# A change to a kernel

A Trainium2 kernel in raw Bass for eight cores. Each change is traced through the code before it is run; then its result is given, and at the end why.

## The inputs

From the reference program:

~~~python
D_MODEL = 1024
BATCH = 8
SEQ = 4096
DEPTH = 1
D_RNN = 1024
RNN_BLOCKS = 16
RNN_BLOCK_W = D_RNN // RNN_BLOCKS
CONV_W = 4
LRU_C = 8.0
N_Q_HEADS = 16
N_KV_HEADS = 4
GROUP = N_Q_HEADS // N_KV_HEADS
HEAD_DIM = 64
D_ATTN = N_Q_HEADS * HEAD_DIM
D_KV = N_KV_HEADS * HEAD_DIM
WINDOW = 128
BLOCK = 128
ALIBI_MAX_BIAS = 8.0
N_BRANCH = 2
EPS = 1e-6
SPLIT_SIZES = (D_RNN, D_RNN, D_ATTN, D_KV, D_KV, D_ATTN, N_BRANCH * D_MODEL)
D_IN = sum(SPLIT_SIZES)
SPLIT_POINTS = tuple(int(v) for v in np.cumsum(SPLIT_SIZES)[:-1])
def setup_inputs(seed: int = 0) -> dict:
    key = jax.random.key(seed)
    ks = jax.random.split(key, 16)
    f32 = jnp.float32
    x = jax.random.normal(ks[0], (BATCH, SEQ, D_MODEL), f32)
    pre_norm_g = 1.0 + 0.05 * jax.random.normal(ks[1], (DEPTH, D_MODEL), f32)
    w_in = jax.random.normal(ks[2], (DEPTH, D_MODEL, D_IN), f32) * D_MODEL ** -0.5
    b_gate = 0.01 * jax.random.normal(ks[3], (DEPTH, N_BRANCH * D_MODEL), f32)
    conv_w = jax.random.normal(ks[4], (DEPTH, CONV_W, D_RNN), f32) * CONV_W ** -0.5
    conv_b = 0.01 * jax.random.normal(ks[5], (DEPTH, D_RNN), f32)
    w_rg_a = jax.random.normal(ks[6], (DEPTH, RNN_BLOCKS, RNN_BLOCK_W, RNN_BLOCK_W), f32) * RNN_BLOCK_W ** -0.5
    b_rg_a = 0.01 * jax.random.normal(ks[7], (DEPTH, RNN_BLOCKS, RNN_BLOCK_W), f32)
    w_rg_x = jax.random.normal(ks[8], (DEPTH, RNN_BLOCKS, RNN_BLOCK_W, RNN_BLOCK_W), f32) * RNN_BLOCK_W ** -0.5
    b_rg_x = 0.01 * jax.random.normal(ks[9], (DEPTH, RNN_BLOCKS, RNN_BLOCK_W), f32)
    a0 = jax.random.uniform(ks[10], (DEPTH, D_RNN), f32, minval=0.9, maxval=0.999)
    a_base = a0 ** (1.0 / LRU_C)
    lru_lambda = jnp.log(a_base) - jnp.log1p(-a_base)
    attn_sinks = 0.5 * jax.random.normal(ks[11], (DEPTH, N_Q_HEADS), f32)
    w_rnn_out = jax.random.normal(ks[12], (DEPTH, D_RNN, D_MODEL), f32) * D_RNN ** -0.5
    w_attn_out = jax.random.normal(ks[13], (DEPTH, D_ATTN, D_MODEL), f32) * D_ATTN ** -0.5
    w_out = jax.random.normal(ks[14], (DEPTH, D_MODEL, D_MODEL), f32) * D_MODEL ** -0.5
    post_norm_g = 1.0 + 0.05 * jax.random.normal(ks[15], (DEPTH, D_MODEL), f32)
    return {"x": x, "pre_norm_g": pre_norm_g, "w_in": w_in, "b_gate": b_gate,
            "conv_w": conv_w, "conv_b": conv_b, "w_rg_a": w_rg_a, "b_rg_a": b_rg_a,
            "w_rg_x": w_rg_x, "b_rg_x": b_rg_x, "lru_lambda": lru_lambda,
            "attn_sinks": attn_sinks, "w_rnn_out": w_rnn_out, "w_attn_out": w_attn_out,
            "w_out": w_out, "post_norm_g": post_norm_g}
~~~

## The kernel

This version passes the check below. Parts that the changes do not touch are left out, as marked.

~~~python
import numpy as np
from contextlib import ExitStack
import concourse.bass as bass
import concourse.mybir as mybir
from concourse.bass_utils import run_bass_kernel_spmd
F32 = mybir.dt.float32
BF16 = mybir.dt.bfloat16
AF = mybir.ActivationFunctionType
ALU = mybir.AluOpType
D = 1024
T = 4096
TC = 512
# ... lines 13 to 24 left out
PV_QS = 80
PV_SINK = 88
PV_N = 104
SLOPES = [2.0 ** (-8.0 * (i + 1) / 16.0) for i in range(16)]
DC_HBA, DC_HBX, DC_HBG, DC_S, DC_HS, DC_NSINK = 0, 8, 16, 32, 40, 48
# ... lines 30 to 39 stand in the diff
def cast_of(piece):
    for i, (p0, p1) in enumerate(CASTS):
        if p0 <= piece < p1:
# ... lines 43 to 45 left out
def steps(nch):
    for tt in range(4):
        yield "Fs", 0, tt
    for tt in range(4):
        yield "Ft", 0, tt
    for n in range(nch + 1):
        rec, mer = n < nch, n > 0
        for i in range(8):
            if rec:
                yield "RX", n, i
# ... lines 56 to 83 left out
        fills = {
# ... lines 85 to 87 left out
            4: [[*nxt("Fs", 0)], [("AG", n, 4)], [("AG", n, 5)]],
            5: [[("AG", n, 6)], [("AG", n, 7)], [*out(2), *nxt("Fs", 1)]],
            6: [[*out(3)], [*nxt("Ft", 0), *nxt("Fs", 2)], [*nxt("Ft", 1), *nxt("Fs", 3)]],
            7: [[*out(4)], [*nxt("Ft", 2)], [*nxt("Ft", 3)]],
# ... lines 92 to 94 left out
        yield "K", n, 0
        yield "Q", n, 0
        yield "Q", n, 1
        yield "K", n, 1
        yield "GA", n, 7
        yield "S", n, 0
        yield "Q", n, 2
        yield "Q", n, 3
        yield "RS", n, 3
# ... lines 104 to 113 stand in the diff
            f = fills[u]
            if u < 8:
                yield "S", n, 2 * u
            yield "T", n, 2 * u - 2
            yield "T", n, 2 * u - 1
            yield from f[0]
# ... lines 120 to 131 stand in the diff
        yield "VP", n, 0
def ring_tiles(ph, ch, i):
    if ph == "GA":
        return [("ga", ch, i), ("gx", ch, i)]
    if ph == "ML":
# ... lines 137 to 163 stand in the diff
        return nc.dram_tensor(name, shape, F32, kind="ExternalInput").ap()
    x = inp("x", [T, D])
# ... lines 166 to 171 left out
    out = nc.dram_tensor("out", [T, D], F32, kind="ExternalOutput").ap()
    scr = nc.dram_tensor("scr", [NP, 128, 8, 256], BF16, kind="Internal").ap()
    sb = nc.alloc_sbuf_tensor
# ... lines 175 to 180 left out
    pv = sb("pv", [128, PV_N], F32)
    dc = sb("dc", [128, 64], F32)
    ident = sb("ident", [128, 128], BF16)
    identf = sb("identf", [128, 128], F32)
# ... lines 185 to 191 stand in the diff
    ygr = [sb("ygr%d" % i, [128, 8, TC], BF16) for i in range(2)]
    yga = sb("yga", [128, 8, TC], BF16)
    mrg = sb("mrg", [128, 8, TC], BF16)
    qT = sb("qT", [128, 8, TC], BF16)
# ... lines 196 to 205 stand in the diff
    cstate = sb("cstate", [128, 8, 4], F32)
    hstate = sb("hstate", [128, 8], F32)
    ssf = sb("ssf", [128, 4], F32)
    rstf = sb("rstf", [128, 4], F32)
# ... lines 210 to 222 stand in the diff
        return PTM[:, n % 2].rearrange("p a b -> p (a b)").bitcast(F32)[:, k * 512:(k + 1) * 512]
    def A(n):
        return AW[:, n % 4, :]
    def W(n):
        return AW[:, 4 + n % 4, :]
    order = list(steps(nch))
    ring = {}
    for ph, ch, i in order:
        for key in ring_tiles(ph, ch, i):
            t = len(ring)
# ... lines 233 to 246 stand in the diff
        S = {name: es.enter_context(nc.semaphore("s_" + name)) for name in SEMS}
        block = es.enter_context(nc.Block())
        def freed(key):
            return S["bank%d" % ring[key][1]]
        def wait_room(e, key):
            t, b, k = ring[key]
            if k:
                e.wait_ge(S["bank%d" % b], k)
        def wait_tile(e, key):
            e.wait_ge(S["tiles"], ring[key][0] + 1)
        def wait_read(e, key):
            t, b, k = ring[key]
            e.wait_ge(S["bank%d" % b], k + 1)
        @block.sync
        def _(e):
            e.dma_start(out=pv[:], in_=pvec).then_inc(S["ld_pv"], 16)
            issued = 0
            def load_x(ch, tt):
                N = ch * 4 + tt
                if N >= 2:
                    e.wait_ge(S["h"], N - 1)
# ... lines 268 to 279 stand in the diff
                            e.wait_ge(S["tiles"], last_tile[issued - NRING] + 1)
                        s = issued % NRING
                        e.dma_start(out=wring[s][:], in_=scr[uses[issued]]).then_inc(S["ws%d" % s], 16)
# ... lines 283 to 290 left out
                elif ph == "S" and i == 4 and ch + 1 < nch:
                    load_x(ch + 1, 0)
                    load_x(ch + 1, 1)
# ... lines 294 to 313 stand in the diff
                wait_room(e, key)
                for d in range(8):
# ... lines 316 to 322 stand in the diff
                        wait_read(e, ("Ft", ch, tt))
                project(("RX", ch, i), weights("RX", ch, i), i % 2, hT[ch % 2])
            def RG(ch, i):
                project(("RG", ch, i), weights("RG", ch, i), i % 2, hT[ch % 2])
            def K(ch, i):
                project(("K", ch, i), weights("K", ch, i), i, hT[ch % 2])
            def Q(ch, i):
                project(("Q", ch, i), weights("Q", ch, i), i % 2, hT[ch % 2])
            def V(ch, i):
                ws = weights("V", ch, i)
                wait_room(e, ("V", ch, i))
                for k in range(2):
                    t0 = (2 * i + k) * 128
                    for d in range(8):
                        ins = e.matmul(bank(("V", ch, i))[:, k * 256:(k + 1) * 256], lhsT=hT[ch % 2][:, d, t0:t0 + 128],
                                       rhs=ws[:, d, :], start=(d == 0), stop=(d == 7))
                ins.then_inc(S["tiles"], 1)
            def GA(ch, c):
# ... lines 341 to 346 left out
                e.matmul(bank(("ga", ch, c))[:], lhsT=wga[:, c, :], rhs=cvb[n % 2][:], start=True, stop=True).then_inc(S["tiles"], 1)
                wait_room(e, ("gx", ch, c))
                e.matmul(bank(("gx", ch, c))[:], lhsT=wgx[:, c, :], rhs=cvb[n % 2][:], start=True, stop=True).then_inc(S["tiles"], 1)
            def Sc(ch, k):
                u, h = k // 2, k % 2
                p, b = u // 4, u % 4
                H = ch * 16 + k
                wait_read(e, ("Q", ch, 4 * p + 2 * h))
                wait_read(e, ("Q", ch, 4 * p + 2 * h + 1))
                wait_read(e, ("K", ch, p))
                for r in range(2):
                    if H:
                        e.wait_ge(S["stt"], 4 * (H - 1) + 2 * r + 2)
                    pr = slice(r * 64, (r + 1) * 64)
                    for jj in range(2):
                        ins = e.matmul(SB[r][:, jj * 256:(jj + 1) * 256], lhsT=qT[pr, 4 * p + 2 * h + jj, b * 128:(b + 1) * 128],
                                       rhs=kbuf[p][pr, b * 128:b * 128 + 256], start=True, stop=True)
# ... lines 364 to 370 stand in the diff
                    for kb in range(2):
                        c0 = ((i // 2 * 2 + kb) * 2 + i % 2) * 128
                        ins = e.transpose(bb[:, c0:c0 + 128], P(H)[:, i, kb * 128:(kb + 1) * 128], ident[:])
                ins.then_inc(S["tiles"], 1)
            def PV(ch, u):
                p, b = u // 4, u % 4
                if u == 0:
                    wait_read(e, ("V", ch, 0))
                    wait_read(e, ("V", ch, 1))
                wait_read(e, ("T", ch, 2 * u))
                wait_read(e, ("T", ch, 2 * u + 1))
# ... lines 382 to 390 stand in the diff
                project(("ml", ch, 2 * m), ws, 0, hT[ch % 2])
                project(("ml", ch, 2 * m + 1), ws, 1, hT[ch % 2])
            def MO(ch, m):
                ws = weights("MO", ch, m)
                if m == 0:
                    e.wait_ge(S["ygr"], ch * 8 + 8)
# ... lines 397 to 403 stand in the diff
                if ch == 0 and k == 0:
                    e.wait_ge(S["ld_wo"], 16)
                if k == 0:
                    e.wait_ge(S["mrg"], ch * 8 + 8)
                wait_room(e, ("O", ch, k))
                for m in range(8):
                    ins = e.matmul(bank(("O", ch, k))[:], lhsT=mrg[:, m, tt * 128:(tt + 1) * 128], rhs=wo[:, m, hf * 512:(hf + 1) * 512],
                                   start=(m == 0), stop=(m == 7))
                ins.then_inc(S["tiles"], 1)
            def Ft(ch, tt):
                N = ch * 4 + tt
                e.wait_ge(S["h"], N + 1)
                if N == 0:
                    e.wait_ge(S["ident"], 1)
                wait_room(e, ("Ft", ch, tt))
                bb = bank(("Ft", ch, tt))[:].bitcast(BF16)
                for d in range(8):
                    ins = e.transpose(bb[:, d * 128:(d + 1) * 128], hb[N % 2][:, d * 128:(d + 1) * 128], ident[:])
                ins.then_inc(S["tiles"], 1)
            e.wait_ge(S["setup_v"], 1)
            for ph, ch, i in order:
                if ph == "RX":
                    RX(ch, i)
                elif ph == "RG":
                    RG(ch, i)
                elif ph == "GA":
                    GA(ch, i)
                elif ph == "K":
                    K(ch, i)
                elif ph == "Q":
                    Q(ch, i)
                elif ph == "V":
                    V(ch, i)
                elif ph == "AG":
                    AG(ch, i)
                elif ph == "S":
                    Sc(ch, i)
                elif ph == "T":
# ... lines 442 to 447 stand in the diff
                    MO(ch, i)
                elif ph == "O":
                    O(ch, i)
                elif ph == "Ft":
                    Ft(ch, i)
        @block.scalar
        def _(e):
            e.wait_ge(S["ld_pv"], 16)
            e.activation(out=dc[:, DC_S:DC_S + 8], in_=pv[:, PV_LAM:PV_LAM + 8], func=AF.Exp, scale=-1.0).then_inc(S["setup_a"], 1)
            e.wait_ge(S["setup_a"], 1)
            e.activation(out=dc[:, DC_S:DC_S + 8], in_=dc[:, DC_S:DC_S + 8], func=AF.Ln, bias=1.0, scale=1.0).then_inc(S["setup_a"], 1)
            for ph, ch, i in order:
                if ph == "Fs":
                    N = ch * 4 + i
                    e.wait_ge(S["xt%d" % (N % 2)], 16 * (N // 2 + 1))
                    if N >= 2:
                        wait_tile(e, ("Ft", (N - 2) // 4, (N - 2) % 4))
# ... lines 465 to 467 left out
                elif ph == "Ft":
                    wait_tile(e, ("Ft", ch, i))
                    if ch >= 2 and i == 0:
                        wait_tile(e, ("ml", ch - 2, 15))
                    e.activation(out=hT[ch % 2][:, :, i * 128:(i + 1) * 128],
                                 in_=bank(("Ft", ch, i))[:].bitcast(BF16).rearrange("p (d t) -> p d t", d=8),
                                 func=AF.Identity).then_inc(freed(("Ft", ch, i)), 1)
                elif ph == "RX":
                    n = ch * 8 + i
                    wait_tile(e, ("RX", ch, i))
# ... lines 478 to 480 left out
                    e.activation(out=xr[n % 2][:, 3:3 + TC], in_=bank(("RX", ch, i))[:], func=AF.Identity).then_inc(freed(("RX", ch, i)), 1)
                elif ph == "CB":
# ... lines 483 to 486 left out
                    e.activation(out=cvb[n % 2][:], in_=cacc[n % 2][:], func=AF.Identity).then_inc(S["cvb"], 1)
                elif ph == "GA":
                    n = ch * 8 + i
                    if n == 0:
                        e.wait_ge(S["setup_v"], 2)
                    if n >= 4:
# ... lines 493 to 500 stand in the diff
                    wait_tile(e, ("gx", ch, i))
                    e.activation(out=W(n), in_=bank(("gx", ch, i))[:], func=AF.Tanh, scale=0.5,
                                 bias=dc[:, DC_HBX + i:DC_HBX + i + 1]).then_inc(freed(("gx", ch, i)), 1)
                    wait_read(e, ("ga", ch, i))
                    e.activation(out=A(n), in_=A(n), func=AF.Exp, scale=dc[:, DC_HS + i:DC_HS + i + 1],
                                 bias=dc[:, DC_HS + i:DC_HS + i + 1]).then_inc(S["a"], 1)
                elif ph == "RS":
                    n = ch * 8 + 2 * i
                    e.wait_ge(S["e2"], n + 2)
                    v = e2[:, n % 4 * 512:n % 4 * 512 + 1024]
                    e.activation(out=v, in_=v, func=AF.Sqrt, scale=-0.25, bias=0.25).then_inc(S["hm"], 1)
# ... lines 512 to 520 stand in the diff
                        e.wait_ge(S["kprev"], 2 * ch - 1 + i)
                    e.activation(out=kbuf[i][:, 128:128 + TC], in_=bank(("K", ch, i))[:], func=AF.Identity).then_inc(freed(("K", ch, i)), 1)
                elif ph == "Q":
                    wait_tile(e, ("Q", ch, i))
                    if ch:
                        e.wait_ge(S["s_full"], 32 * ch - (16 if i < 4 else 0))
                    e.activation(out=qT[:, i, :], in_=bank(("Q", ch, i))[:], func=AF.Identity,
                                 scale=pv[:, PV_QS + i:PV_QS + i + 1]).then_inc(freed(("Q", ch, i)), 1)
                elif ph == "V":
                    wait_tile(e, ("V", ch, i))
                    if ch:
                        e.wait_ge(S["vprev"], ch)
                    e.activation(out=vbuf[:, 1 + 2 * i:3 + 2 * i, :], in_=bank(("V", ch, i))[:].rearrange("p (t d) -> p t d", t=2),
                                 func=AF.Identity).then_inc(freed(("V", ch, i)), 1)
                elif ph == "AG":
                    wait_tile(e, ("AG", ch, i))
                    e.wait_ge(S["ygr"], ch * 8 + 8)
                    e.wait_ge(S["hst"], ch * 8 + 8)
                    e.activation(out=AW[:, i, :], in_=bank(("AG", ch, i))[:], func=AF.Tanh, scale=0.5).then_inc(S["agt"], 1)
                elif ph == "S":
                    H = ch * 16 + i
# ... lines 542 to 554 stand in the diff
                    if U >= 2:
                        wait_tile(e, ("PV", (U - 2) // 8, (U - 2) % 8))
                    if ch:
                        e.wait_ge(S["mrg"], ch * 8)
# ... lines 559 to 564 stand in the diff
                        e.wait_ge(S["mrg"], n - 1)
                    if i < 2:
                        wait_tile(e, ("PV", ch, 7))
                    for k in range(2):
                        wait_tile(e, ("ml", ch, 2 * i + k))
                        e.activation(out=M(n, k), in_=bank(("ml", ch, 2 * i + k))[:], func=AF.Tanh, scale=0.5,
                                     bias=dc[:, DC_HBG + k * 8 + i:DC_HBG + k * 8 + i + 1]).then_inc(freed(("ml", ch, 2 * i + k)), 1)
                elif ph == "O":
                    N, hf = ch * 4 + i // 2, i % 2
                    k = 2 * N + hf
                    wait_tile(e, ("O", ch, i))
# ... lines 576 to 579 left out
                    e.activation(out=junk[:], in_=bank(("O", ch, i))[:], func=AF.Square,
                                 accum_out=sso[:, N % 2 * 2 + hf:N % 2 * 2 + hf + 1]).then_inc(S["osq"], 1)
        @block.vector
        def _(e):
# ... lines 584 to 587 left out
            e.memset(vbuf[:, 0, :], 0.0)
            e.memset(cstate[:], 0.0)
            e.memset(hstate[:], 0.0).then_inc(S["setup_v"], 1)
            e.wait_ge(S["identf"], 2)
            e.tensor_copy(out=ident[:], in_=identf[:]).then_inc(S["ident"], 1)
# ... lines 593 to 601 stand in the diff
                            op0=ALU.mult).then_inc(S["setup_v"], 1)
            for ph, ch, i in order:
                if ph == "Fs":
                    N = ch * 4 + i
# ... lines 606 to 608 left out
                    e.scalar_tensor_tensor(out=hb[N % 2][:], in0=xt[N % 2][:], scalar=rstf[:, N % 4:N % 4 + 1], in1=gpre[:],
                                           op0=ALU.mult, op1=ALU.mult).then_inc(S["h"], 1)
                elif ph == "CV":
                    n = ch * 8 + i
                    wait_read(e, ("RX", ch, i))
                    e.wait_ge(S["xrh"], n + 1)
                    e.wait_ge(S["cv0"], n + 1)
                    for k in (2, 1, 0):
                        ins = e.scalar_tensor_tensor(out=cacc[n % 2][:], in0=xr[n % 2][:, k:k + TC],
                                                     scalar=pv[:, PV_CW + i * 4 + k:PV_CW + i * 4 + k + 1],
                                                     in1=cacc[n % 2][:], op0=ALU.mult, op1=ALU.add)
                        if k == 2:
                            ins.then_inc(S["cva"], 1)
                            e.wait_ge(S["cva"], n + 1)
                        elif k == 1:
                            ins.then_inc(S["cvb_"], 1)
                            e.wait_ge(S["cvb_"], n + 1)
                        else:
                            ins.then_inc(S["cv"], 1)
                elif ph == "GA":
# ... lines 629 to 631 left out
                    e.scalar_tensor_tensor(out=W(n), in0=W(n), scalar=1.0, in1=cacc[n % 2][:], op0=ALU.add,
                                           op1=ALU.mult).then_inc(S["w"], 1)
# ... lines 634 to 640 stand in the diff
                    e.wait_ge(S["u"], n + 1)
                    if ch:
                        e.wait_ge(S["hst"], n - 7)
                    e.tensor_tensor_scan(out=W(n), data0=A(n), data1=W(n), initial=hstate[:, i:i + 1],
                                         op0=ALU.mult, op1=ALU.add).then_inc(S["y"], 1)
                    e.wait_ge(S["y"], n + 1)
                    e.tensor_copy(out=hstate[:, i:i + 1], in_=W(n)[:, TC - 1:TC]).then_inc(S["hst"], 1)
# ... lines 648 to 654 stand in the diff
                    e.wait_ge(S["agt"], k + 1)
                    e.scalar_tensor_tensor(out=AW[:, i, :], in0=AW[:, i, :], scalar=1.0, in1=bank(("AG", ch, i))[:], op0=ALU.add,
                                           op1=ALU.mult).then_inc(freed(("AG", ch, i)), 1)
                elif ph == "S":
                    H = ch * 16 + i
                    u, h, s = i // 2, i % 2, H % 2
                    p = u // 4
# ... lines 662 to 668 stand in the diff
                        e.wait_ge(S["s_full"], 2 * H + k // 2 + 1)
# ... lines 670 to 705 stand in the diff
                        wait_tile(e, ("mo", ch, 2 * i + k))
                        wait_read(e, ("ml", ch, 2 * i + k))
                        e.scalar_tensor_tensor(out=M(n, k), in0=M(n, k), scalar=1.0, in1=bank(("mo", ch, 2 * i + k))[:], op0=ALU.add,
                                               op1=ALU.mult).then_inc(freed(("mo", ch, 2 * i + k)), 1)
                elif ph == "O":
# ... lines 711 to 715 left out
                    e.wait_ge(S["osq"], 2 * N + hf + 1)
                    e.tensor_tensor(out=ot[N % 2][:, hf * 512:(hf + 1) * 512], in0=bank(("O", ch, i))[:],
# ... lines 718 to 727 stand in the diff
            e.wait_ge(S["identf"], 1)
            e.affine_select(out=identf[:], in_=identf[:], pattern=[[-1, 128]], compare_op=ALU.not_equal, fill=1.0, base=0,
# ... lines 730 to 736 left out
            e.wait_ge(S["setup_v"], 1)
            e.wait_ge(S["ld_pv"], 16)
            for ph, ch, i in order:
                if ph == "Fs":
                    N = ch * 4 + i
# ... lines 742 to 749 left out
                elif ph == "RX":
# ... lines 751 to 756 left out
                    wait_read(e, ("RX", ch, i))
                    e.wait_ge(S["xrh"], n + 1)
                    e.tensor_copy(out=cstate[:, i, 0:3], in_=xr[n % 2][:, TC:TC + 3]).then_inc(S["cst"], 1)
                elif ph == "CV":
# ... lines 761 to 764 left out
                    e.tensor_scalar(out=cacc[n % 2][:], in0=xr[n % 2][:, 3:3 + TC], scalar1=pv[:, PV_CW + i * 4 + 3:PV_CW + i * 4 + 4],
                                    scalar2=pv[:, PV_CB + i:PV_CB + i + 1], op0=ALU.mult, op1=ALU.add).then_inc(S["cv0"], 1)
                elif ph == "GA":
                    n = ch * 8 + i
                    e.wait_ge(S["a"], n + 1)
                    if n >= 4:
                        e.wait_ge(S["u"], n - 3)
                    if ch and i < 4:
                        wait_tile(e, ("T", ch - 1, 15))
                    e.tensor_tensor(out=e2[:, n % 4 * 512:n % 4 * 512 + 512], in0=A(n), in1=A(n), op=ALU.mult).then_inc(S["e2"], 1)
                elif ph == "RY":
                    n = ch * 8 + i
                    e.wait_ge(S["hm"], ch * 4 + i // 2 + 1)
                    e.wait_ge(S["w"], n + 1)
                    e.tensor_tensor(out=W(n), in0=W(n), in1=e2[:, n % 4 * 512:n % 4 * 512 + 512], op=ALU.mult).then_inc(S["u"], 1)
                elif ph == "KP":
                    e.wait_ge(S["s_full"], 32 * ch + 16 * (i + 1))
                    wait_read(e, ("K", ch, i))
                    e.tensor_copy(out=kbuf[i][:, 0:128], in_=kbuf[i][:, TC:TC + 128]).then_inc(S["kprev"], 1)
                elif ph == "VP":
                    wait_tile(e, ("PV", ch, 7))
                    wait_read(e, ("V", ch, 1))
                    e.tensor_copy(out=vbuf[:, 0, :], in_=vbuf[:, 4, :]).then_inc(S["vprev"], 1)
                elif ph == "MO":
                    n = ch * 8 + i
                    wait_read(e, ("mo", ch, 2 * i))
                    wait_read(e, ("mo", ch, 2 * i + 1))
                    if ch and i == 0:
                        wait_tile(e, ("O", ch - 1, 7))
                    e.tensor_tensor(out=mrg[:, i, :], in0=M(n, 0), in1=M(n, 1), op=ALU.add).then_inc(S["mrg"], 1)
                elif ph == "O" and i % 2:
                    N = ch * 4 + i // 2
                    s = sso[:, 4 + N % 4:5 + N % 4]
# ... lines 798 to 801 left out
                    e.tensor_tensor(out=s, in0=sso[:, k:k + 1], in1=sso[:, k + 1:k + 2], op=ALU.add).then_inc(S["ssr"], 1)
                    e.wait_ge(S["ssr"], N + 1)
                    e.tensor_scalar(out=s, in0=s, scalar1=1.0 / D, scalar2=4.0 * EPS, op0=ALU.mult, op1=ALU.add).then_inc(S["ssr1"], 1)
# ... lines 805 to 808 left out
def _layouts(pre_norm_g, w_in, b_gate, conv_w, conv_b, w_rg_a, b_rg_a, w_rg_x, b_rg_x,
             lru_lambda, attn_sinks, w_rnn_out, w_attn_out, w_out, post_norm_g):
    f = np.float32
    W = np.ascontiguousarray(w_in[0], dtype=f)
    Wd = W.reshape(8, 128, 6656)
    o_rx, o_rg, o_q, o_k, o_v, o_ag, o_ml = 0, 1024, 2048, 3072, 3328, 3584, 4608
    def cols(c0, n):
        return Wd[:, :, c0:c0 + n].transpose(1, 0, 2)
# ... lines 817 to 833 stand in the diff
    wO = np.ascontiguousarray(w_out[0].reshape(8, 128, 1024).transpose(1, 0, 2), dtype=f)
    wG = np.zeros((2, 128, 8, 128), f)
# ... lines 836 to 839 left out
    pvec = np.zeros((128, PV_N), f)
    pvec[:, PV_CW:PV_CW + 32] = conv_w[0].reshape(4, 8, 128).transpose(2, 1, 0).reshape(128, 32)
    pvec[:, PV_CB:PV_CB + 8] = conv_b[0].reshape(8, 128).T
    pvec[:, PV_BA:PV_BA + 8] = b_rg_a[0].reshape(8, 128).T
    pvec[:, PV_BX:PV_BX + 8] = b_rg_x[0].reshape(8, 128).T
    pvec[:, PV_LAM:PV_LAM + 8] = lru_lambda[0].reshape(8, 128).T
    pvec[:, PV_BG:PV_BG + 16] = b_gate[0].reshape(16, 128).T
# ... lines 847 to 877 left out
~~~

## The check

Each version is built for the chip and then run in the instruction-level simulator with its race detector on. The run must end, and the outputs must be finite and agree with the reference within bounds. A version can fail by a data race, a semaphore race, a deadlock, NaN or inf, wrong values, a read of memory that it has not written, or a refusal by the build. The simulator fills memory that was never written with NaN and refuses most reads of bytes that still belong to an earlier tile.

## Change 1, to the kernel above

~~~diff
--- before.py
+++ after.py
@@ -30,10 +30,10 @@
 P_RX, P_RG, P_K, P_V, P_Q, P_AG, P_ML, P_MO = 0, 4, 8, 9, 10, 14, 18, 26
 SEMS = """setup_v setup_a identf ident tiles bank0 bank1 bank2 bank3 bank4 bank5
  ld_pv ld_gpre ld_gpost ld_dmask ld_wga ld_wgx ld_wo
- ws0 ws1 ws2 ws3 ws4 ws5 xt0 xt1 xres0 xres1 xres2 st0 st1 st2
+ ws0 ws1 ws2 ws3 ws4 ws5 xt0 xt1 xres0 xres1 st0 st1
  ssf rs1 rstf h
  xrh cst cv0 cva cvb_ cv cvb a e2 w hm u y hst tg ygr
- agt s_full stt ex rc nrm snk kprev vprev
+ agt s_full stt ex rc snk yg kprev vprev
  mrg osq ssr ssr1 ssr2 ob""".split() + ["cast%d" % i for i in range(15)]
 CASTS = [(0, 1), (4, 5), (1, 2), (5, 6), (2, 3), (6, 7), (3, 4), (7, 8), (8, 10), (10, 12), (12, 14), (14, 18), (18, 22), (22, 26),
          (26, 34)]
@@ -104,10 +104,8 @@
         yield "S", n, 1
         yield "RG", n, 6
         yield "V", n, 0
-        yield "N", n, 0
         yield "RY", n, 6
         yield "V", n, 1
-        yield "N", n, 1
         yield "RG", n, 7
         yield "RY", n, 7
         for u in range(1, 9):
@@ -120,12 +118,9 @@
             if u < 8:
                 yield "S", n, 2 * u + 1
             yield from f[1]
-            if u < 8:
-                yield "N", n, 2 * u
             yield "PV", n, u - 1
             yield from f[2]
-            if u < 8:
-                yield "N", n, 2 * u + 1
+            yield "YT", n, u - 1
             if u == 4:
                 yield "KP", n, 0
         yield "KP", n, 1
@@ -137,27 +132,27 @@
         return [("ml", ch, 2 * i), ("ml", ch, 2 * i + 1)]
     if ph == "MO":
         return [("mo", ch, 2 * i), ("mo", ch, 2 * i + 1)]
-    if ph in ("RX", "RG", "K", "Q", "V", "AG", "T", "PV", "O", "Ft"):
+    if ph in ("RX", "RG", "K", "Q", "V", "AG", "T", "PV", "YT", "O", "Ft"):
         return [(ph, ch, i)]
     return []
 def pieces_of(ph, i):
     if ph == "RX":
-        return P_RX + i // 2
+        return [P_RX + i // 2]
     if ph == "RG":
-        return P_RG + i // 2
+        return [P_RG + i // 2]
     if ph == "K":
-        return P_K
+        return [P_K]
     if ph == "V":
-        return P_V
+        return [P_V]
     if ph == "Q":
-        return P_Q + i // 2
+        return [P_Q + i // 2]
     if ph == "AG":
-        return P_AG + i // 2
+        return [P_AG + i // 4 * 2, P_AG + i // 4 * 2 + 1]
     if ph == "ML":
-        return P_ML + i
+        return [P_ML + i]
     if ph == "MO":
-        return P_MO + i
-    return None
+        return [P_MO + i]
+    return []
 def build_program(nch=NCH):
     nc = bass.Bass("TRN2", target_bir_lowering=False)
     def inp(name, shape):
@@ -185,7 +180,7 @@
     wring = [sb("wring%d" % i, [128, 8, 256], BF16) for i in range(NRING)]
     xt = [sb("xt%d" % i, [128, 1024], F32) for i in range(2)]
     hb = [sb("hb%d" % i, [128, 1024], BF16) for i in range(2)]
-    xres = [sb("xres%d" % i, [128, 1024], F32) for i in range(3)]
+    xres = [sb("xres%d" % i, [128, 1024], F32) for i in range(2)]
     ot = [sb("ot%d" % i, [128, 1024], F32) for i in range(2)]
     junk = sb("junk", [128, 512], BF16)
     hT = [sb("hT%d" % i, [128, 8, TC], BF16) for i in range(2)]
@@ -196,10 +191,12 @@
     kbuf = [sb("kbuf%d" % p, [128, 128 + TC], BF16) for p in range(2)]
     vbuf = sb("vbuf", [128, 5, 256], BF16)
     SC = [sb("SC%d" % i, [128, 4, 257], F32) for i in range(2)]
-    PE_ = sb("probs", [128, 4, 4, 256], BF16)
+    probs = sb("probs", [128, 4, 4, 258], BF16)
+    yo = [sb("yo%d" % i, [128, 512], F32) for i in range(2)]
+    yg = [sb("yg%d" % i, [128, 512], BF16) for i in range(2)]
     PTM = sb("PTM", [128, 2, 4, 512], BF16)
     AW = sb("AW", [128, 8, TC], F32)
-    TG = [sb("TG%d" % i, [128, TC], F32) for i in range(3)]
+    TG = [sb("TG%d" % i, [128, TC], F32) for i in range(2)]
     xr = [sb("xr%d" % i, [128, 3 + TC], F32) for i in range(2)]
     cacc = [sb("cacc%d" % i, [128, TC], F32) for i in range(2)]
     cvb = [sb("cvb%d" % i, [128, TC], BF16) for i in range(2)]
@@ -210,13 +207,13 @@
     sso = sb("sso", [128, 8], F32)
     nhalf = sb("nhalf", [128, 1], F32)
     nm = [sb("nm%d" % i, [128, 4], F32) for i in range(2)]
-    den = [sb("den%d" % i, [128, 4], F32) for i in range(2)]
-    rden = [sb("rden%d" % i, [128, 4], F32) for i in range(2)]
+    den = [sb("den%d" % i, [128, 8], F32) for i in range(2)]
+    rden = [sb("rden%d" % i, [128, 8], F32) for i in range(2)]
     BK = [nc.alloc_psum_tensor("bk%d" % i, [128, 512], F32) for i in range(6)]
     SB = [nc.alloc_psum_tensor("sbk%d" % i, [128, 512], F32) for i in range(2)]
-    e2 = PE_[:].rearrange("p a b c -> p (a b c)").bitcast(F32)
+    e2 = probs[:].rearrange("p a b c -> p (a b c)").bitcast(F32)
     def P(H):
-        return PE_[:, H % 4]
+        return probs[:, H % 4]
     def PT(U):
         return PTM[:, U % 2]
     def M(n, k):
@@ -233,14 +230,12 @@
             ring[key] = (t, t % 6, t // 6)
     uses, use_of, last_tile = [], {}, []
     for ph, ch, i in order:
-        p = pieces_of(ph, i)
-        if p is None:
-            continue
-        if (ch, p) not in use_of:
-            use_of[ch, p] = len(uses)
-            uses.append(p)
-            last_tile.append(0)
-        last_tile[use_of[ch, p]] = ring[ring_tiles(ph, ch, i)[-1]][0]
+        for p in pieces_of(ph, i):
+            if (ch, p) not in use_of:
+                use_of[ch, p] = len(uses)
+                uses.append(p)
+                last_tile.append(0)
+            last_tile[use_of[ch, p]] = ring[ring_tiles(ph, ch, i)[-1]][0]
     def bank(key):
         return BK[ring[key][1]]
     with ExitStack() as es:
@@ -268,12 +263,11 @@
                 e.dma_start(out=xt[N % 2][:], in_=x[N * 128:(N + 1) * 128, :]).then_inc(S["xt%d" % (N % 2)], 16)
             def load_res(ch, tt):
                 N = ch * 4 + tt
-                if N >= 3:
-                    e.wait_ge(S["st%d" % (N % 3)], 16 * (N // 3))
-                e.dma_start(out=xres[N % 3][:], in_=x[N * 128:(N + 1) * 128, :]).then_inc(S["xres%d" % (N % 3)], 16)
+                if N >= 2:
+                    e.wait_ge(S["st%d" % (N % 2)], 16 * (N // 2))
+                e.dma_start(out=xres[N % 2][:], in_=x[N * 128:(N + 1) * 128, :]).then_inc(S["xres%d" % (N % 2)], 16)
             for ph, ch, i in order:
-                p = pieces_of(ph, i)
-                if p is not None:
+                for p in pieces_of(ph, i):
                     while issued < min(use_of[ch, p] + NRING, len(uses)):
                         e.wait_ge(S["cast%d" % cast_of(uses[issued])], 16)
                         if issued >= NRING:
@@ -294,20 +288,20 @@
                 elif ph == "Ft" and ch and i < 2:
                     load_x(ch, i + 2)
                 elif ph == "ML" and i == 6:
-                    for tt in range(3):
-                        load_res(ch, tt)
+                    load_res(ch, 0)
+                    load_res(ch, 1)
                 elif ph == "O" and i % 2:
                     N = ch * 4 + i // 2
                     e.wait_ge(S["ob"], N + 1)
-                    e.dma_start(out=out[N * 128:(N + 1) * 128, :], in_=xres[N % 3][:]).then_inc(S["st%d" % (N % 3)], 16)
-                    if i // 2 == 0:
-                        load_res(ch, 3)
-            for s in range(3):
-                e.wait_ge(S["st%d" % s], 16 * ((nch * 4 - s + 2) // 3))
+                    e.dma_start(out=out[N * 128:(N + 1) * 128, :], in_=xres[N % 2][:]).then_inc(S["st%d" % (N % 2)], 16)
+                    if i // 2 < 2:
+                        load_res(ch, i // 2 + 2)
+            for s in range(2):
+                e.wait_ge(S["st%d" % s], 16 * nch * 2)
         @block.tensor
         def _(e):
-            def weights(ph, ch, i):
-                k = use_of[ch, pieces_of(ph, i)]
+            def weights(ph, ch, i, j=0):
+                k = use_of[ch, pieces_of(ph, i)[j]]
                 e.wait_ge(S["ws%d" % (k % NRING)], 16 * (k // NRING + 1))
                 return wring[k % NRING]
             def project(key, ws, j, rhs):
@@ -316,7 +310,14 @@
                     ins = e.matmul(bank(key)[:], lhsT=ws[:, d, j * 128:(j + 1) * 128], rhs=rhs[:, d, :], start=(d == 0), stop=(d == 7))
                 ins.then_inc(S["tiles"], 1)
             def AG(ch, i):
-                project(("AG", ch, i), weights("AG", ch, i), i % 2, hT[ch % 2])
+                t0 = i % 4 * 128
+                wait_room(e, ("AG", ch, i))
+                for k in range(2):
+                    ws = weights("AG", ch, i, k)
+                    for d in range(8):
+                        ins = e.matmul(bank(("AG", ch, i))[:, k * 256:(k + 1) * 256], lhsT=hT[ch % 2][:, d, t0:t0 + 128],
+                                       rhs=ws[:, d, :], start=(d == 0), stop=(d == 7))
+                ins.then_inc(S["tiles"], 1)
             def RX(ch, i):
                 if i == 0:
                     for tt in range(4):
@@ -364,7 +365,7 @@
                     ins.then_inc(S["s_full"], 1)
             def Tr(ch, k):
                 H = ch * 16 + k
-                e.wait_ge(S["nrm"], 4 * (H + 1))
+                e.wait_ge(S["ex"], 4 * (H + 1))
                 wait_room(e, ("T", ch, k))
                 bb = bank(("T", ch, k))[:].bitcast(BF16)
                 for i in range(4):
@@ -382,9 +383,19 @@
                 wait_room(e, ("PV", ch, u))
                 for r in range(2):
                     c0 = (2 * p + r) * 64
-                    for kb in range(2):
-                        ins = e.matmul(bank(("PV", ch, u))[r * 64:(r + 1) * 64, :], lhsT=vbuf[:, b + kb, c0:c0 + 64],
-                                       rhs=PT(u)[:, r * 2 + kb, :], start=(kb == 0), stop=(kb == 1))
+                    for j in range(4):
+                        o0 = (4 * r + j) * 64
+                        for kb in range(2):
+                            ins = e.matmul(bank(("PV", ch, u))[:, o0:o0 + 64], lhsT=PT(u)[:, r * 2 + kb, j * 128:(j + 1) * 128],
+                                           rhs=vbuf[:, b + kb, c0:c0 + 64], start=(kb == 0), stop=(kb == 1))
+                ins.then_inc(S["tiles"], 1)
+            def YT(ch, u):
+                U = ch * 8 + u
+                e.wait_ge(S["yg"], U + 1)
+                wait_room(e, ("YT", ch, u))
+                bb = bank(("YT", ch, u))[:].bitcast(BF16)
+                for c in range(4):
+                    ins = e.transpose(bb[:, c * 128:(c + 1) * 128], yg[U % 2][:, c * 128:(c + 1) * 128], ident[:])
                 ins.then_inc(S["tiles"], 1)
             def ML(ch, m):
                 ws = weights("ML", ch, m)
@@ -397,7 +408,7 @@
                 project(("mo", ch, 2 * m), ws, 0, ygr[ch % 2])
                 if m == 0:
                     for u in range(8):
-                        wait_read(e, ("PV", ch, u))
+                        wait_read(e, ("YT", ch, u))
                 project(("mo", ch, 2 * m + 1), ws, 1, yga)
             def O(ch, k):
                 tt, hf = k // 2, k % 2
@@ -442,6 +453,8 @@
                     Tr(ch, i)
                 elif ph == "PV":
                     PV(ch, i)
+                elif ph == "YT":
+                    YT(ch, i)
                 elif ph == "ML":
                     ML(ch, i)
                 elif ph == "MO":
@@ -493,8 +506,7 @@
                         e.wait_ge(S["ygr"], n - 3)
                         e.wait_ge(S["hst"], n - 3)
                     if ch and i < 4:
-                        for u in range(8):
-                            wait_read(e, ("PV", ch - 1, u))
+                        e.wait_ge(S["yg"], 8 * ch)
                     wait_tile(e, ("ga", ch, i))
                     e.activation(out=A(n), in_=bank(("ga", ch, i))[:], func=AF.Tanh, scale=0.5,
                                  bias=dc[:, DC_HBA + i:DC_HBA + i + 1]).then_inc(freed(("ga", ch, i)), 1)
@@ -512,9 +524,9 @@
                 elif ph == "RG":
                     n = ch * 8 + i
                     wait_tile(e, ("RG", ch, i))
-                    if n >= 3:
-                        e.wait_ge(S["ygr"], n - 2)
-                    e.activation(out=TG[n % 3][:], in_=bank(("RG", ch, i))[:], func=AF.Tanh, scale=0.5).then_inc(S["tg"], 1)
+                    if n >= 2:
+                        e.wait_ge(S["ygr"], n - 1)
+                    e.activation(out=TG[n % 2][:], in_=bank(("RG", ch, i))[:], func=AF.Tanh, scale=0.5).then_inc(S["tg"], 1)
                 elif ph == "K":
                     wait_tile(e, ("K", ch, i))
                     if ch:
@@ -542,13 +554,20 @@
                     s = H % 2
                     if H == 0:
                         e.wait_ge(S["setup_v"], 2)
-                    if H >= 2:
-                        e.wait_ge(S["snk"], H - 1)
-                        e.wait_ge(S["rc"], H - 1)
+                    u, h = i // 2, i % 2
+                    U = ch * 8 + u
+                    if U >= 2:
+                        e.wait_ge(S["rc"], U - 1)
+                    if H >= 4:
+                        wait_tile(e, ("T", (H - 4) // 16, (H - 4) % 16))
+                    if i < 4:
+                        e.wait_ge(S["u"], ch * 8 + (8 if i >= 2 else 6))
+                    e.wait_ge(S["snk"], H // 8 * 2 + h + 1)
                     for k in range(4):
+                        c = 4 * (k // 2) + 2 * h + k % 2
                         e.wait_ge(S["stt"], 4 * H + k + 1)
-                        e.activation(out=SC[s][:, k, :], in_=SC[s][:, k, :], func=AF.Exp, scale=-1.0, bias=nm[s][:, k:k + 1],
-                                     accum_out=den[s][:, k:k + 1]).then_inc(S["ex"], 1)
+                        e.activation(out=P(H)[:, k, 0:257], in_=SC[s][:, k, :], func=AF.Exp, scale=-1.0, bias=nm[s][:, k:k + 1],
+                                     accum_out=den[U % 2][:, c:c + 1]).then_inc(S["ex"], 1)
                 elif ph == "T":
                     U, h = ch * 8 + i // 2, i % 2
                     wait_tile(e, ("T", ch, i))
@@ -559,6 +578,14 @@
                     e.activation(out=PT(U)[:, :, h * 256:(h + 1) * 256],
                                  in_=bank(("T", ch, i))[:].bitcast(BF16).rearrange("p (a b) -> p a b", a=4),
                                  func=AF.Identity).then_inc(freed(("T", ch, i)), 1)
+                elif ph == "YT":
+                    p, b = i // 4, i % 4
+                    wait_tile(e, ("YT", ch, i))
+                    if ch and i == 0:
+                        wait_tile(e, ("mo", ch - 1, 15))
+                    e.activation(out=yga[:, 4 * p:4 * p + 4, b * 128:(b + 1) * 128],
+                                 in_=bank(("YT", ch, i))[:].bitcast(BF16)[:, 0:512].rearrange("p (j q) -> p j q", j=4),
+                                 func=AF.Identity).then_inc(freed(("YT", ch, i)), 1)
                 elif ph == "ML":
                     n = ch * 8 + i
                     if n >= 2:
@@ -593,9 +620,6 @@
             e.wait_ge(S["ld_pv"], 16)
             e.tensor_scalar(out=dc[:, DC_HBA:DC_HBA + 16], in0=pv[:, PV_BA:PV_BA + 16], scalar1=0.5, scalar2=None, op0=ALU.mult)
             e.tensor_scalar(out=dc[:, DC_HBG:DC_HBG + 16], in0=pv[:, PV_BG:PV_BG + 16], scalar1=0.5, scalar2=None, op0=ALU.mult)
-            for h in range(2):
-                e.tensor_scalar(out=SC[h][:, :, 256:257], in0=pv[:, PV_SINK + 4 * h:PV_SINK + 4 * h + 4].rearrange("p (a b) -> p a b", b=1),
-                                scalar1=-1.0, scalar2=None, op0=ALU.mult)
             e.tensor_scalar(out=dc[:, DC_NSINK:DC_NSINK + 16], in0=pv[:, PV_SINK:PV_SINK + 16], scalar1=-1.0, scalar2=None, op0=ALU.mult)
             e.wait_ge(S["setup_a"], 2)
             e.tensor_scalar(out=dc[:, DC_HS:DC_HS + 8], in0=dc[:, DC_S:DC_S + 8], scalar1=-4.0, scalar2=None,
@@ -634,7 +658,7 @@
                 elif ph == "RG":
                     n = ch * 8 + i
                     e.wait_ge(S["tg"], n + 1)
-                    e.scalar_tensor_tensor(out=TG[n % 3][:], in0=TG[n % 3][:], scalar=1.0, in1=bank(("RG", ch, i))[:], op0=ALU.add,
+                    e.scalar_tensor_tensor(out=TG[n % 2][:], in0=TG[n % 2][:], scalar=1.0, in1=bank(("RG", ch, i))[:], op0=ALU.add,
                                            op1=ALU.mult).then_inc(freed(("RG", ch, i)), 1)
                 elif ph == "RY":
                     n = ch * 8 + i
@@ -648,7 +672,7 @@
                     wait_read(e, ("RG", ch, i))
                     if ch >= 2:
                         wait_tile(e, ("mo", ch - 2, 14))
-                    e.scalar_tensor_tensor(out=ygr[ch % 2][:, i, :], in0=TG[n % 3][:], scalar=0.5, in1=W(n), op0=ALU.mult,
+                    e.scalar_tensor_tensor(out=ygr[ch % 2][:, i, :], in0=TG[n % 2][:], scalar=0.5, in1=W(n), op0=ALU.mult,
                                            op1=ALU.mult).then_inc(S["ygr"], 1)
                 elif ph == "AG":
                     k = ch * 8 + i
@@ -662,7 +686,12 @@
                     if H == 0:
                         e.wait_ge(S["ld_dmask"], 16)
                     if H >= 2:
-                        e.wait_ge(S["nrm"], 4 * (H - 1))
+                        e.wait_ge(S["ex"], 4 * (H - 1))
+                    if u % 4 == 0:
+                        c0 = DC_NSINK + 8 * p + 4 * h
+                        if H == 0:
+                            e.wait_ge(S["setup_v"], 2)
+                        e.tensor_copy(out=SC[s][:, :, 256:257], in_=dc[:, c0:c0 + 4].rearrange("p (a b) -> p a b", b=1)).then_inc(S["snk"], 1)
                     msk = dmask[:, 1, :] if ch == 0 and u % 4 == 0 else dmask[:, 0, :]
                     for k in range(4):
                         hd = 8 * p + 4 * h + k
@@ -670,36 +699,25 @@
                         e.tensor_tensor_reduce(out=SC[s][:, k, 0:256], in0=SB[k // 2][:, k % 2 * 256:(k % 2 + 1) * 256], in1=msk,
                                                scale=-SLOPES[head(p, h, k)], scalar=dc[:, DC_NSINK + hd:DC_NSINK + hd + 1],
                                                op0=ALU.add, op1=ALU.min, accum_out=nm[s][:, k:k + 1]).then_inc(S["stt"], 1)
-                elif ph == "N":
-                    H = ch * 16 + i
-                    u, h, s = i // 2, i % 2, H % 2
-                    e.wait_ge(S["ex"], 4 * (H + 1))
-                    if H >= 2:
-                        e.wait_ge(S["nrm"], 4 * (H - 1))
-                    e.reciprocal(out=rden[s][:], in_=den[s][:]).then_inc(S["rc"], 1)
-                    e.wait_ge(S["rc"], H + 1)
-                    if H >= 4:
-                        wait_tile(e, ("T", (H - 4) // 16, (H - 4) % 16))
-                    if i < 4:
-                        e.wait_ge(S["u"], ch * 8 + (8 if i >= 2 else 6))
-                    for k in range(4):
-                        e.tensor_scalar(out=P(H)[:, k, :], in0=SC[s][:, k, 0:256], scalar1=rden[s][:, k:k + 1], scalar2=None,
-                                        op0=ALU.mult).then_inc(S["nrm"], 1)
-                    pn = ((u + 1) % 8) // 4
-                    e.tensor_copy(out=SC[s][:, :, 256:257],
-                                  in_=dc[:, DC_NSINK + 8 * pn + 4 * h:DC_NSINK + 8 * pn + 4 * h + 4].rearrange("p (a b) -> p a b", b=1)
-                                  ).then_inc(S["snk"], 1)
                 elif ph == "PV":
-                    p, b = i // 4, i % 4
+                    p, b, U = i // 4, i % 4, ch * 8 + i
+                    e.wait_ge(S["ex"], 8 * (U + 1))
+                    if U >= 2:
+                        wait_read(e, ("PV", (U - 2) // 8, (U - 2) % 8))
+                    e.reciprocal(out=rden[U % 2][:], in_=den[U % 2][:]).then_inc(S["rc"], 1)
+                    e.wait_ge(S["rc"], U + 1)
                     wait_tile(e, ("PV", ch, i))
-                    for j in range(4):
-                        wait_read(e, ("AG", ch, 4 * p + j))
-                    if ch and i == 0:
-                        wait_tile(e, ("mo", ch - 1, 15))
-                    e.scalar_tensor_tensor(out=yga[:, 4 * p:4 * p + 4, b * 128:(b + 1) * 128],
-                                           in0=bank(("PV", ch, i))[:].rearrange("p (j q) -> p j q", j=4), scalar=0.5,
-                                           in1=AW[:, 4 * p:4 * p + 4, b * 128:(b + 1) * 128], op0=ALU.mult,
-                                           op1=ALU.mult).then_inc(freed(("PV", ch, i)), 1)
+                    if U >= 2:
+                        e.wait_ge(S["yg"], U - 1)
+                    e.tensor_tensor(out=yo[U % 2][:].rearrange("p (a b) -> p a b", a=8), in0=bank(("PV", ch, i))[:].rearrange("p (a b) -> p a b", a=8),
+                                    in1=rden[U % 2][:].rearrange("p (a b) -> p a b", b=1).broadcast_to([128, 8, 64]),
+                                    op=ALU.mult).then_inc(freed(("PV", ch, i)), 1)
+                    wait_read(e, ("PV", ch, i))
+                    wait_read(e, ("AG", ch, i))
+                    if U >= 2:
+                        wait_tile(e, ("YT", (U - 2) // 8, (U - 2) % 8))
+                    e.scalar_tensor_tensor(out=yg[U % 2][:], in0=yo[U % 2][:], scalar=0.5, in1=AW[:, i, :], op0=ALU.mult,
+                                           op1=ALU.mult).then_inc(S["yg"], 1)
                 elif ph == "MO":
                     n = ch * 8 + i
                     for k in range(2):
@@ -718,10 +736,10 @@
                                     in1=gpost[:, hf * 512:(hf + 1) * 512], op=ALU.mult).then_inc(freed(("O", ch, i)), 1)
                     if hf == 1:
                         e.wait_ge(S["ssr2"], N + 1)
-                        e.wait_ge(S["xres%d" % (N % 3)], 16 * (N // 3 + 1))
+                        e.wait_ge(S["xres%d" % (N % 2)], 16 * (N // 2 + 1))
                         wait_read(e, ("O", ch, i - 1))
                         wait_read(e, ("O", ch, i))
-                        e.scalar_tensor_tensor(out=xres[N % 3][:], in0=ot[N % 2][:], scalar=sso[:, 4 + N % 4:5 + N % 4], in1=xres[N % 3][:],
+                        e.scalar_tensor_tensor(out=xres[N % 2][:], in0=ot[N % 2][:], scalar=sso[:, 4 + N % 4:5 + N % 4], in1=xres[N % 2][:],
                                                op0=ALU.mult, op1=ALU.add).then_inc(S["ob"], 1)
         @block.gpsimd
         def _(e):
@@ -817,17 +835,15 @@
     def headcols(o, t):
         p, j = t // 4, t % 4
         return [cols(o + (8 * p + j) * 64, 64), cols(o + (8 * p + 4 + j) * 64, 64)]
-    perm = np.concatenate([np.arange(hd * 64, hd * 64 + 64) for t in range(8)
-                           for hd in (8 * (t // 4) + t % 4, 8 * (t // 4) + 4 + t % 4)])
     wr = w_rnn_out[0].reshape(8, 128, 1024).transpose(1, 0, 2)
-    wa = w_attn_out[0][perm].reshape(8, 128, 1024).transpose(1, 0, 2)
+    wa = w_attn_out[0].reshape(8, 128, 1024).transpose(1, 0, 2)
     def cat(parts):
         return np.concatenate(parts, axis=2)
     pieces = [cols(o_rx + k * 256, 256) for k in range(4)]
     pieces += [cols(o_rg + k * 256, 256) for k in range(4)]
     pieces += [cols(o_k, 256), cols(o_v, 256)]
     pieces += [cat(headcols(o_q, 2 * k) + headcols(o_q, 2 * k + 1)) for k in range(4)]
-    pieces += [cat(headcols(o_ag, 2 * k) + headcols(o_ag, 2 * k + 1)) for k in range(4)]
+    pieces += [cols(o_ag + k * 256, 256) for k in range(4)]
     pieces += [cat([cols(o_ml + m * 128, 128), cols(o_ml + 1024 + m * 128, 128)]) for m in range(8)]
     pieces += [cat([wr[:, :, m * 128:(m + 1) * 128], wa[:, :, m * 128:(m + 1) * 128]]) for m in range(8)]
     wP = np.stack(pieces).astype(f)
~~~

### Trace

1. Diff inventory, in order.
- SEMS: drops `xres2`, `st2`, `nrm`; adds `yg`.
- `steps`: the `N` phases go; `YT` follows each `PV`.
- `ring_tiles` and `pieces_of`: `YT` takes a bank; pieces become lists, and `AG` uses two.
- Buffers: `xres` 3→2, `TG` 3→2, new `yo` and `yg`, `probs` rows 256→258, `den`/`rden` 4→8 columns; `e2` and `P` view `probs`.
- Sync: the residual loads and stores go modulo 2.
- Tensor: `AG` becomes token-major, `Tr` waits on `ex`, `PV` is query-major, `YT` transposes.
- Scalar: `GA` waits on `yg`; `RG` modulo 2; `S` writes exp straight into `P(H)`; `YT` evacuates to `yga`.
- Vector: the sink copy moves into `S`, `N` is removed, `PV` normalises and gates.
- - Layouts: natural order for `wa` and `ag`.

2. Residual slots. `load_res` for N=2 waits `st0` >= 16, which the store of N=0 gives; N=3 waits `st1` >= 16. In the next chunk N=4 waits `st0` >= 32, given by the store of N=2. The tail waits 16·nch·2 per slot, which is two stores per chunk. These counts agree.

3. Weight pieces. At `AG` 0 the uses are a and a+1. The first piece issues up to a+5; the second issues a+6, waiting for `last_tile[a]`, the tile of `AG` 3. Tensor already has both pieces that it needs. The visible `AG` 4 to 7 steps contain no store or other new piece before `AG` 7, so that blocking closes there. The fills for u=1 to 3 are left out.

4. `TG`. `RG` n waits `ygr` >= n-1, so product n-2 is finished. `RG` 7 stands after `RY` 6 and needs only `RY` 5. Earlier interleaving is left out.

5. Sink counts. Vector copies at u%4==0: H=0 gives `snk` 1, H=1 gives 2, H=8 gives 3, H=9 gives 4. Scalar waits `H // 8 * 2 + h + 1`, which is 1, 2, 3, 4. The copy waits `ex` >= 4(H-1), so the previous reader of that SC buffer has finished. H=0 waits `setup_v` 2 for the source in `dc`.

6. `den` and `rden`. Scalar waits `rc` >= U-1, so the reciprocal of U-2 is complete before `den[U % 2]` is rewritten. Columns `4 * (k // 2) + 2 * h + k % 2` over h=0,1 and k=0..3 cover 0 to 7. Vector waits `ex` >= 8(U+1), then the freed bank of PV U-2, before it rewrites `rden`. Closed in both directions.

7. `PV` and `YT`. Eight groups of 64 columns each open and close in turn in one bank. The Trainium skill's PSUM page says `first_mm` clears bits and not data, so finished groups keep their values. Heads land at (4r+j)·64, matching den column 4r+j and the natural order of gate and `wa`. `yg` reuse waits for the YT tile of U-2, `yo` for `yg` >= U-1, and `yga` for the previous `mo` 15. `MO` waits the YT reads. Scalar `S` of unit u needs the reciprocal of u-2, emitted one iteration earlier, so no cycle appears.

8. Operands and space. The exp output is bf16 in SBUF with an fp32 accumulator. `yg` is bf16, and its transpose goes to a bf16 view of one bank. The rearranged reciprocal `[128, 8, 1]` broadcast is an SBUF input beside one PSUM input. Per partition: `xres` -4096, `TG` -2048, `yo` +4096, `yg` +2048, `probs` +64, `den`/`rden` +64; the net is +128 bytes. The total cannot be formed from the printed lines.

9. `probs` against `e2`. The view is flat: `e2 = probs[:].rearrange("p a b c -> p (a b c)").bitcast(F32)`. In bf16 elements, `e2` slot m is [1024m, 1024m+1024). P(H) starts at 1032·(H%4), because a row is 4·258. The two grids no longer coincide. Does each wait still cover the overlap?
- P(0): rows at 0, 258, 516, 774, each 257 long, last element 1030. It touches slots 0 and 1, last used by n=4 and 5. `u` >= 6 covers them.
- P(1): starts at 1032; k=3 covers 1806 to 2062. Slot 2 starts at 2048, so elements 2048 to 2062 lie in slot 2, which belongs to n=6.
- P(2): starts at 2064 and touches slots 2 and 3; its wait is 8. P(3) starts at 3096 and waits 8.

10. The wait for i=1 is `e.wait_ge(S["u"], ch * 8 + (8 if i >= 2 else 6))`, thus 6 in chunk 0. That proves only that gpsimd `RY` 0 to 5 are done. `RY` 6 on gpsimd reads `e2[:, n % 4 * 512:...]` with n=6, fp32 columns 1024 to 1535, and increments `u` to 7. The exp of H=1, k=3 overwrites fp32 columns 1024 to 1030 (and half of 1031).

11. Can another line order them? The phase list is `RS` 3, `S` 1, `RG` 6, `V` 0, `RY` 6. Scalar runs `RS` 3 and later the H=1 exps. Gpsimd `RY` 6 waits `hm` (RS 3) and `w`, so it starts only after the Sqrt and runs beside the exps. The exp's other waits at H=1 are `snk` and `stt`; neither `rc` nor the `T` wait applies, since U=0 and H<4. `stt` leads to vector `S` 1, which waits `s_full`; tensor's score matmuls wait Q and K evacuations and earlier `stt`. Vector waits `u` >= 7 only in its own `RY` 6, later in its queue. Nothing in this chain follows gpsimd's `RY` 6. The program order of phases binds each engine separately.

12. The reverse direction, next chunk: gpsimd `GA` with i<4 waits the tile of `T` 15 of the previous chunk, so all P reads are complete before `e2` is rewritten. That side holds.

13. Weighing. Counts, mappings and new buffers hold; a space refusal cannot be checked but growth is tiny. The write of P(1)'s tail into slot 2 is unordered against the gpsimd read of the same bytes, in chunk 0 and every later chunk. If the exp came first, some of W(6) would also be wrong, but the unordered pair itself is present on every schedule. The forecast is a data race between ScalarE's exp for H=1 and gpsimd's `RY` 6.

Verdict before the run: it fails with a data race (chance of passing: 6 in 100).

### Result

The version failed with a data race.

~~~text
RaceCondition: Single-core race (core 0)
WRITE(probs) without proper synchronization with prior op READ(probs) which is Pool instruction #70, but this WRITE is only synchronized with Pool instructions through #69.
Prior Instruction I-21330 :  PL TensorTensor out=[dt.float32@AW_set+3072:[[4096, 128], [1, 512]]] in=[dt.float32@AW_set+3072:[[4096, 128], [1, 512]], dt.float32@probs_set+1024:[[2064, 128], [1, 512]]] op=AluOpType.mult  update:S[s_u]++1
Current Instruction I-12628 : ACT Activation out=[dt.bfloat16@probs_set+1806:[[4128, 128], [1, 257]], dt.float32@den0_set+7:[[8, 128], [1, 1]]] in=[dt.float32@SC1_set+771:[[1028, 128], [1, 257]], dt.float32@nm1_set+3:[[4, 128], [1, 1]], -1, 0] func=ActivationFunctionType.Exp  update:S[s_ex]++1
~~~

## Trying a fix

Steps 9 and 10 found this. Pool #70 is `RY` 6, reading 512 fp32 columns of `probs_set+1024`; the Exp at `probs_set+1806` is H=1, k=3. Its `u` wait of 6 stops at #69. Slot i=1 must wait for 7.

~~~diff
--- before.py
+++ after.py
@@ -562,5 +562,5 @@
                         wait_tile(e, ("T", (H - 4) // 16, (H - 4) % 16))
                     if i < 4:
-                        e.wait_ge(S["u"], ch * 8 + (8 if i >= 2 else 6))
+                        e.wait_ge(S["u"], ch * 8 + min(6 + i, 8))
                     e.wait_ge(S["snk"], H // 8 * 2 + h + 1)
                     for k in range(4):
~~~

The waits become 6, 7, 8, 8, which cover every `e2` slot that P(0) to P(3) touch. No cycle appears: `RY` 6 on gpsimd needs `RS` 3 and the `w` of `GA` 7's predecessor, all emitted before `S` 1. The next chunk's `GA` already waits for `T` 15. What remains is a hidden second fault, perhaps in the left-out interleaving behind the two `TG` buffers or in values; the printed counts and head mappings agree, so passing is likely. Chance of passing: 87 in 100.

The patched version passed the check.

The pass confirms that `u` >= 7 for H=1 orders the exp after `RY` 6, without a deadlock; the patched version was not run on a chip. The patch cures the fault and keeps all of the change. It orders slightly more than the overlap needs: k=0 to 2 of H=1 end by element 1804, below slot 2, yet wait as well. One sentence of the try is inexact: the `u` wait of 6 stops at `RY` 5. In the phase list the gpsimd instruction just before `RY` 6 is that of `GA` 7, so #69 is `GA` 7, and ScalarE reached it through the wait of `RS` 3 for `e2` >= 8. No printed line shows another place to mend.

## Why change 1 failed

The rule comes from the code: a wait on `u` must count the `RY` of every `e2` slot that the exp's rows touch. With 256-wide rows P(1) was bf16 elements 1024 to 2047, exactly `e2` slot 1 (n=5), so 6 sufficed in the passing kernel; slots and P rows shared one grid. The change also moved the write. VectorE made it in `N` 1, which stood after `RY` 6 in the phase list, and VectorE's own `RY` 6 waits for `u` >= 7. ScalarE's `S` 1 stands before `RY` 6 and has no such wait, so the wider rows met a wait of 6 with nothing else behind it.

Results on a chip could be wrong too: the Trainium skill's architecture page calls unsynchronized concurrent access to one memory a real hazard, and an exp landing first would corrupt part of W(6) (not run).

The trace in hindsight. Steps 9 to 11 decided it, and they hold: step 9 set the 1032-element P grid against the 1024-element slots, step 10 found that the wait of 6 leaves out `RY` 6, and step 11 searched `hm`, `stt`, `snk`, `rc` and the `T` wait for another order. The pass of the patched version, which alters only the `u` wait of ScalarE's `S`, leaves steps 2 to 8 and 12 without a simulator complaint. Steps 3 and 4 noted left-out lines for the fills and the earlier `RG` order, and no finding rests on them. The later chunks named in step 13 appear in no message.

To carry over. When a buffer's rows are widened and another name views the same bytes flat, recompute which slots of the one each slot of the other covers, and recheck every wait whose count assumed that the two grids coincide. When a write moves to another engine or phase, also list the waits that stood before it in its old queue, because they may no longer order it.
